# A change to a kernel

A Trainium2 kernel in Tile. Each change is traced through the code before it is run; then its result is given, and at the end why.

## The inputs

From the reference program:

~~~python
D_MODEL = 1024
BATCH = 1
SEQ = 1024
DEPTH = 1
D_CONV = D_MODEL // 2
CONV_WIDTH = 3
D_SSM = D_MODEL // 2
SSM_GROUP_DIM = 16
SSM_GROUPS = D_SSM // SSM_GROUP_DIM
SSM_STATE = 64
SSM_DT_MIN = 1e-3
SSM_DT_MAX = 1e-1
MLA_HEADS = 8
QK_NOPE = 64
QK_ROPE = 32
V_HEAD = 64
Q_LORA = D_MODEL // 4
KV_LORA = D_MODEL // 8
D_ATTN = MLA_HEADS * V_HEAD
ROPE_THETA = 10000.0
Q_BLOCK = 128
N_BRANCHES = 3
IN_MIX = 3 * D_CONV + D_SSM + Q_LORA + KV_LORA + QK_ROPE
N_IN = IN_MIX + N_BRANCHES * D_MODEL
IN_SPLITS = (
    D_CONV,
    2 * D_CONV,
    3 * D_CONV,
    3 * D_CONV + D_SSM,
    3 * D_CONV + D_SSM + Q_LORA,
    3 * D_CONV + D_SSM + Q_LORA + KV_LORA,
    IN_MIX,
    IN_MIX + D_MODEL,
    IN_MIX + 2 * D_MODEL,
)
N_EXPERTS = 32
N_EXPERT_GROUPS = 8
EXPERTS_PER_GROUP = N_EXPERTS // N_EXPERT_GROUPS
TOPK_GROUPS = 1
TOP_K = 2
D_EXPERT = D_MODEL // 4
EXPERT_BLOCK = 128
DEEPNORM_ALPHA = (2 * DEPTH) ** 0.25
DEEPNORM_BETA = (8 * DEPTH) ** -0.25
~~~

The reference program's inputs, by name, type and shape:

~~~text
x: float32 [1, 1024, 1024]
c: float32 [1, 1024]
positions: int32 [1, 1024]
w_ada: float32 [1, 1024, 6144]
b_ada: float32 [1, 6144]
w_in: float32 [1, 1024, 5536]
conv_w: float32 [1, 3, 512]
ssm_a_re: float32 [1, 32, 64]
ssm_a_im: float32 [1, 32, 64]
ssm_b_re: float32 [1, 32, 64, 16]
ssm_b_im: float32 [1, 32, 64, 16]
ssm_c_re: float32 [1, 32, 16, 64]
ssm_c_im: float32 [1, 32, 16, 64]
ssm_d: float32 [1, 512]
ssm_log_dt: float32 [1, 32]
ssm_w_glu: float32 [1, 512, 1024]
q_norm: float32 [1, 256]
w_uq: float32 [1, 256, 768]
kv_norm: float32 [1, 128]
w_uk: float32 [1, 128, 512]
w_uv: float32 [1, 128, 512]
w_up_conv: float32 [1, 512, 1024]
w_up_ssm: float32 [1, 512, 1024]
w_up_attn: float32 [1, 512, 1024]
w_o: float32 [1, 1024, 1024]
ln_g: float32 [1, 2, 1024]
ln_b: float32 [1, 2, 1024]
router_w: float32 [1024, 32]
router_bias: float32 [32]
exp_w1: float32 [1, 32, 1024, 256]
exp_w3: float32 [1, 32, 1024, 256]
exp_w2: float32 [1, 32, 256, 1024]
shared_w1: float32 [1, 1024, 256]
shared_w3: float32 [1, 1024, 256]
shared_w2: float32 [1, 256, 1024]
~~~

## The kernel

This version passes the check below. Parts that the changes do not touch are left out, as marked.

~~~python
import math
from contextlib import ExitStack
import numpy as np
import concourse.bass as bass
import concourse.tile as tile
from concourse import mybir
from concourse.masks import make_identity
F32 = mybir.dt.float32
F32R = mybir.dt.float32r
BF = mybir.dt.bfloat16
I32 = mybir.dt.int32
AF = mybir.ActivationFunctionType
ALU = mybir.AluOpType
AX = mybir.AxisListType
PSUM = bass.MemoryType.PSUM
DRAM = bass.MemoryType.DRAM
D = 1024
S = 1024
NT = S // 128
KT = D // 128
H = 8
DK = 96
E = 32
BLK = 128
MAXB = 2 * S // BLK + E - 1
# ... lines 26 to 31 stand in the diff
RMS_EPS = 1e-6
NEG = -1e30
MAGIC = 1.5 * 2.0 ** 23
def _parts(x, bits):
    out = []
    for _ in range(3):
        e = 2.0 ** (math.floor(math.log2(abs(x))) - bits + 1)
        out.append(math.floor(x / e) * e)
        x -= out[-1]
    return (*out, x)
PIO2 = _parts(math.pi / 2, 8)
INV_FREQ = np.float32(10000.0) ** (-np.arange(0, 32, 2, dtype=np.float32) / np.float32(32))
T_U, T_CQ, T_CKV, T_KR, T_CONV = 0, 4, 6, 7, 8
T_GC, T_GS, T_GA = 20, 28, 36
def bc(ap, axis, n):
    v = ap.unsqueeze(axis)
    shape = list(v.shape)
    shape[axis] = n
    return v.to_broadcast(shape)
class K:
# ... lines 52 to 57 left out
    def ps(self, tag):
        return self.psum.tile([128, 512], F32, name="ps_" + tag, tag=tag, bufs=self.banks[tag])
    def banks_for(self, **banks):
# ... lines 61 to 63 left out
        self.pst_ = self.ctx.enter_context(ExitStack())
        self.psum = self.pst_.enter_context(self.tc.tile_pool(name="psum", bufs=1, space=PSUM, reuse_waits="tile"))
        self.banks = banks
    def load(self, src, n=1024, pool=None):
        t = (pool or self.rawp).tile([128, 1024], F32, name="raw", tag="raw")
        self.nc.sync.dma_start(out=t[:, :n], in_=src)
        return t
    def split_into(self, hi, lo, src, hi_eng="act", lo_eng="dve"):
        nc = self.nc
        if hi_eng == "act":
            nc.scalar.copy(out=hi, in_=src)
        else:
            nc.vector.tensor_copy(out=hi, in_=src)
        e = nc.vector if lo_eng == "dve" else nc.gpsimd
        e.tensor_tensor(out=lo, in0=src, in1=hi.bitcast(F32), op=ALU.subtract)
    def split(self, src, n=1024, **kw):
        hi = self.whip.tile([128, 1024], F32R, name="whi", tag="whi")
        lo = self.whip.tile([128, 1024], F32R, name="wlo", tag="wlo")
        self.split_into(hi[:, :n], lo[:, :n], src[:, :n], **kw)
        return hi, lo
    def mm3(self, ps, wh, wl, xh, xl, first, last):
        mm = self.nc.tensor.matmul
        mm(ps, wl, xh, start=first, stop=False)
        mm(ps, wh, xl, start=False, stop=False)
        mm(ps, wh, xh, start=False, stop=last)
# ... lines 89 to 97 left out
    def proj(self, t, evac):
        raw = self.load(self.a["w_in"][t].rearrange("p k m -> p (k m)"))
        wh, wl = self.split(raw)
        for n in range(2):
            ps = self.ps("mm")
            for k in range(KT):
                self.mm3(ps, wh[:, k * 128:(k + 1) * 128], wl[:, k * 128:(k + 1) * 128],
                         self.hh[k][:, n * 512:(n + 1) * 512], self.hl[k][:, n * 512:(n + 1) * 512],
                         k == 0, k == KT - 1)
            evac(n, ps)
    def build(self):
        with ExitStack() as ctx:
# ... lines 110 to 112 left out
            pool = lambda st, name, **kw: st.enter_context(tc.tile_pool(name=name, bufs=1, reuse_waits="tile", **kw))
            self.dram = ctx.enter_context(tc.tile_pool(name="dram", bufs=1, space=DRAM))
# ... lines 115 to 119 left out
            self.sga, self.mgd = dt("sga", [KT, 128, S]), dt("mgd", [KT, 128, S])
            self.adad = dt("adad", [4, D])
            self.x1d, self.h2d, self.yd = dt("x1d", [S, D]), dt("h2d", [S, D]), dt("yd", [2 * S, D])
            stream, ear, ost, est, wst = (ctx.enter_context(ExitStack()) for _ in range(5))
# ... lines 124 to 148 left out
            for k in range(KT):
                raw = self.load(self.a["w_o"][k])
                self.nc.gpsimd.tensor_tensor(out=raw[:], in0=raw[:], in1=g1[:], op=ALU.mult)
                self.wo.append(self.pair(k))
                self.split_into(self.wo[k][:, 0], self.wo[k][:, 1], raw[:])
# ... lines 154 to 159 left out
            with ExitStack() as st:
                self.banks_for(tr=2, th=1, h=2, y=3)
# ... lines 162 to 166 left out
    def part(self, z, c):
        return self.mgp.tile([128, KT, 256], F32R, name=f"m{z}{c}", tag=f"m{z}{c}")
    def pair(self, n, dt=F32R):
        if isinstance(n, str):
            return self.mgp.tile([128, 2, D], dt, name="q" + n, tag="m" + n)
        return self.wop.tile([128, 2, D], dt, name=f"wo{n}", tag=f"wo{n}")
    def bslot(self, i, dt=F32):
        return self.basep.tile([128, D], dt, name=f"b{i}", tag=f"b{i}")
    def open_stream(self, st, side, raws, parts):
        self.rawp = st.enter_context(self.tc.tile_pool(name="rawp", bufs=raws, side=side, reuse_waits="tile"))
        self.whip = st.enter_context(self.tc.tile_pool(name="whip", bufs=parts, side=side, reuse_waits="tile"))
# ... lines 178 to 185 left out
    def ada_load(self, c, k, pool=None):
        src = self.a["w_ada"][k * 128:(k + 1) * 128, c * D:(c + 1) * D]
        if pool is None:
            return self.load(src)
        w = pool.tile([128, D], F32, name="wada", tag="wada", bufs=6)
        self.nc.sync.dma_start(out=w[:], in_=src)
# ... lines 192 to 199 left out
    def ada_col(self, out, acc, c, rows=128):
        ps = self.ps("mm")
        for j in range(8):
            self.nc.tensor.matmul(ps[:, j:j + 1], acc[:, j * 128:(j + 1) * 128], self.ones[0:rows, 0:1], start=True, stop=True)
        self.nc.vector.tensor_tensor(out=out, in0=ps[:, 0:8], in1=self.bcol[:, c * 8:c * 8 + 8], op=ALU.add)
    def mixer(self):
        tc, nc = self.tc, self.nc
        with ExitStack() as hs:
            hpool = hs.enter_context(tc.tile_pool(name="hpool", bufs=1, reuse_waits="tile"))
            self.hslot = lambda n, k, dt=F32R: hpool.tile([128, S], dt, name=f"{n}{k}", tag=f"{n[:2]}{k}")
            with ExitStack() as st:
                self.sgp = st.enter_context(tc.tile_pool(name="sgp", bufs=1, reuse_waits="tile"))
                self.s5p = st.enter_context(tc.tile_pool(name="s5p", bufs=1, reuse_waits="tile"))
                self.banks_for(mm=4, ss=4)
                with ExitStack() as s2:
                    self.s5t = s2.enter_context(tc.tile_pool(name="s5t", bufs=1, side="right", reuse_waits="tile"))
                    self.adap = s2.enter_context(tc.tile_pool(name="adap", bufs=1, reuse_waits="tile"))
# ... lines 217 to 222 left out
                with tc.tile_pool(name="s5q", bufs=1, reuse_waits="tile") as self.s5q:
                    prep = [self.s5_prep(q) for q in range(2)]
                    self.proj_u()
                    for q in range(4):
                        self.s5_run(q, prep[q])
                        if q < 2:
                            prep.append(self.s5_prep(q + 2))
# ... lines 230 to 232 left out
                with tc.tile_pool(name="qkv", bufs=1, reuse_waits="tile") as self.qkv:
                    self.proj_qkv()
                    self.gates_att(6, KT)
            with ExitStack() as st:
                self.brp = st.enter_context(tc.tile_pool(name="brp", bufs=1, reuse_waits="tile"))
                self.zst = st.enter_context(ExitStack())
                self.zp = self.zst.enter_context(tc.tile_pool(name="zp", bufs=1, side="right", reuse_waits="tile"))
                self.banks_for(mm=4, up=4)
# ... lines 241 to 255 left out
    def front(self):
        tc, nc, a, P = self.tc, self.nc, self.a, self.adap
        v, act = nc.vector, nc.scalar
        cT = P.tile([128, KT], F32, name="cT")
        act.dma_start(out=cT[:], in_=a["c"])
        xs = [self.hslot("hhx", i, F32) for i in range(NT)]
        for i in range(NT):
# ... lines 263 to 265 left out
        self.cond = self.cst.tile([128, KT], F32, name="cond")
        act.activation(out=self.cond[:], in_=cT[:], func=AF.Sigmoid)
        v.tensor_tensor(out=self.cond[:], in0=self.cond[:], in1=cT[:], op=ALU.mult)
        ht = [self.hslot("hlt", k, F32) for k in range(KT)]
        st = P.tile([128, 5, NT], F32, name="lnst")
        for h in range(2):
            hs = slice(4 * h, 4 * h + 4)
# ... lines 273 to 277 left out
            self.rsqrt(st[:, 2, hs], st[:, 1, hs], st[:, 3, hs], LN_EPS)
            v.scalar_tensor_tensor(out=st[:, 4, hs], in0=st[:, 0, hs], scalar=-1.0, in1=st[:, 2, hs], op0=ALU.mult, op1=ALU.mult)
            for i in range(4 * h, 4 * h + 4):
                act.activation(out=xs[i][:], in_=xs[i][:], func=AF.Identity, scale=st[:, 2, i:i + 1], bias=st[:, 4, i:i + 1])
            for k in range(KT):
# ... lines 283 to 287 left out
        pr = [self.ps("mm") for _ in range(2)]
        row, acc = P.tile([1, D], F32, name="arow"), P.tile([128, D], F32, name="acc")
        for k in range(KT):
            w = self.ada_load(0, k, P)
            for n in range(2):
                nc.tensor.matmul(pr[n][0:1, :], self.cond[:, k:k + 1], w[:, n * 512:(n + 1) * 512], start=k == 0, stop=k == KT - 1)
# ... lines 294 to 301 left out
        for k in range(KT):
            t = P.tile([128, S], F32, name="ht", tag="ht", bufs=2)
            act.activation(out=t[:], in_=ht[k][:], func=AF.Identity, scale=col[:, 8 + k:9 + k], bias=col[:, k:k + 1])
            self.hh.append(self.hslot("hh", k))
            self.hl.append(self.hslot("hl", k))
            self.split_into(self.hh[k][:], self.hl[k][:], t[:], hi_eng="dve")
# ... lines 308 to 327 left out
    def sincos(self, sin, cos, x, pool, shape, e):
# ... lines 329 to 334 left out
        src = x
        for part in PIO2:
            e.tensor_scalar(out=p[:], in0=k[:], scalar1=-part, scalar2=None, op0=ALU.mult)
            e.tensor_tensor(out=r[:], in0=src, in1=p[:], op=ALU.add)
            src = r[:]
# ... lines 340 to 376 left out
    def s5_params(self):
        nc, a, P = self.nc, self.a, self.s5p
# ... lines 379 to 389 left out
        nc.scalar.dma_start(out=pos[:], in_=bass.AP(a["positions"].tensor, 0, [[0, 16], [128, 8], [1, 128]]))
# ... lines 391 to 408 left out
        for dst, src in ((csd[0, 0:16], cs[:, 16:]), (csd[0, 16:32], cs[:, 16:]), (csd[1, 0:16], nsn[:]),
                         (csd[1, 16:32], sn[:, 16:])):
            nc.scalar.dma_start(out=dst.rearrange("f (b t) -> (f b) t", b=8), in_=src)
# ... lines 412 to 429 left out
        for i in range(9):
            src, dst = max(0, i - 3), max(0, i - 2)
            s0, s1, d0, d1 = z[:, src, 0], z[:, src, 1], z[:, dst, 0], z[:, dst, 1]
# ... lines 433 to 459 left out
        for g in range(2):
            sl = slice(64 * g, 64 * g + 64)
# ... lines 462 to 467 left out
        nc.gpsimd.affine_select(out=self.dmask[96:128, :], in_=self.dmask[96:128, :], pattern=[[-1, 16]],
                                compare_op=ALU.is_equal, fill=0.0, base=-16, channel_multiplier=1)
# ... lines 470 to 480 left out
    def proj_qkv(self):
# ... lines 482 to 493 left out
        for n in range(2):
            sl = slice(n * 512, (n + 1) * 512)
# ... lines 496 to 508 left out
        def evac(n, ps):
            sl = slice(n * 512, (n + 1) * 512)
# ... lines 511 to 518 left out
    def s5_prep(self, q):
# ... lines 520 to 522 left out
        pr = slice(4 * q, 4 * q + 4)
# ... lines 524 to 571 left out
    def s5_run(self, q, mats):
# ... lines 573 to 607 left out
        py = [self.ps("ss"), self.ps("ss")]
        for g in range(4):
# ... lines 610 to 613 left out
            for z in range(2):
                for h in range(2):
                    sl = slice(64 * h, 64 * h + 64)
# ... lines 617 to 627 left out
    def up(self, src, m, hi, lo, evac):
        if m % 2 == 0:
            raw = self.load(src[m // 2].rearrange("p m k f -> p (m k f)"))
            self.upw = self.split(raw)
        wh, wl = (w[:, (m % 2) * 512:(m % 2 + 1) * 512] for w in self.upw)
        for n in range(2):
            ps = self.ps("up")
            sl = slice(n * 512, (n + 1) * 512)
            for k in range(4):
                ks = slice(k * 128, (k + 1) * 128)
                self.mm3(ps[:], wh[:, ks], wl[:, ks], hi[:, k, sl], lo[:, k, sl], k == 0, k == 3)
            evac(n, ps)
    def gate(self, t, pool=None):
        sg = (pool or self.brp).tile([128, S], F32, name="sg", tag="sg", bufs=2)
        def evac(n, ps):
            self.nc.scalar.activation(out=sg[:, n * 512:(n + 1) * 512], in_=ps[:], func=AF.Sigmoid)
        self.proj(t, evac)
        return sg
    def branches(self):
        nc, P = self.nc, self.brp
        v = nc.vector
        mg = [P.tile([128, S], F32, name=f"mg{m}") for m in range(KT)]
# ... lines 650 to 653 left out
        for t in range(4):
# ... lines 655 to 659 left out
            def evac_c(n, ps, gx=gx):
                sl = slice(2 + n * 512, 2 + (n + 1) * 512)
                v.tensor_tensor(out=gx[:, sl], in0=ps[:], in1=gx[:, sl], op=ALU.mult)
            def evac_b(n, ps, gx=gx, cv=cv, t=t):
                sl = slice(n * 512, (n + 1) * 512)
# ... lines 665 to 670 left out
                self.split_into(ah[:, t, sl], al[:, t, sl], cv[:, sl])
# ... lines 672 to 674 left out
        for m in range(KT):
            sg = self.gate(T_GC + m)
            def evac(n, ps, m=m, sg=sg):
                sl = slice(n * 512, (n + 1) * 512)
# ... lines 679 to 681 left out
        for t in range(4):
# ... lines 683 to 686 left out
            self.split_into(gh[:, t], gl[:, t], g[:], hi_eng="dve")
        z = self.zp.tile([128, 4, S], F32, name="z")
        for t in range(4):
            pv = []
            self.up(self.a["w_glu"], 2 * t, gh, gl, lambda n, ps: pv.append(ps))
            def evac(n, ps, t=t, pv=pv):
                sl = slice(n * 512, (n + 1) * 512)
                nc.scalar.activation(out=z[:, t, sl], in_=ps[:], func=AF.Sigmoid)
# ... lines 695 to 697 left out
        for t in range(4):
            self.split_into(zh[:, t], zl[:, t], z[:, t])
        self.zst.close()
        self.early()
        for m in range(KT):
            sg = self.gate(T_GS + m)
            def evac(n, ps, m=m, sg=sg):
                sl = slice(n * 512, (n + 1) * 512)
# ... lines 706 to 709 left out
    def early(self):
        P = self.ear.enter_context(self.tc.tile_pool(name="earp", bufs=1, side="right", reuse_waits="tile"))
        two = lambda n: [P.tile([128, S], F32R, name=n + z) for z in "hl"]
        self.ukv, self.ckv = two("ukv"), two("ckv")
        for (hi, lo), src in ((self.ukv, self.a["w_ukv"]), (self.ckv, self.cqd[2])):
            self.split_into(hi[:], lo[:], self.load(src)[:])
    def attention(self):
        nc, P, a = self.nc, self.att, self.a
# ... lines 718 to 720 left out
        vh, vl = f("vh", NT, 512, dt=F32R), f("vl", NT, 512, dt=F32R)
        for i in range(NT):
            ps = self.ps("S")
            ts = slice(i * 128, (i + 1) * 128)
            self.mm3(ps[:], ckh[:, ts], ckl[:, ts], ukvh[:, 512:], ukvl[:, 512:], True, True)
            self.split_into(vh[:, i], vl[:, i], ps[:])
# ... lines 727 to 729 left out
        for src, hi, lo in ((a["w_uq"][0].rearrange("p h k m -> p (h k m)"), fl(uqh, 0), fl(uql, 0)),
                            (self.cqd[0], ch[:, 0], cl[:, 0]), (self.cqd[1], ch[:, 1], cl[:, 1]),
                            (a["w_uq"][1].rearrange("p h k m -> p (h k m)"), fl(uqh, 1), fl(uql, 1))):
            self.split_into(hi, lo, self.load(src)[:])
# ... lines 734 to 737 left out
        for i in range(2):
            nc.gpsimd.memset(msk[i][:], 0.0)
            nc.gpsimd.affine_select(out=msk[i][:], in_=msk[i][:], pattern=[[-1, 256]], compare_op=ALU.is_ge,
                                    fill=NEG, base=128 * i, channel_multiplier=1)
# ... lines 742 to 745 left out
        for i in range(2):
            self.split_into(kh[i][64:128, :], kl[i][64:128, :], krt[64:128, :])
        scale = DK ** -0.5
        for h in range(H):
# ... lines 750 to 752 left out
            for n in range(2):
                sl = slice(n * 512, (n + 1) * 512)
                ps = self.ps("G")
                for k in range(2):
                    self.mm3(ps[:], uqh[:, h, k], uql[:, h, k], ch[:, k, sl], cl[:, k, sl], k == 0, k == 1)
                qf = f("qf", 512, tag="qf", bufs=2)
                v.tensor_tensor(out=qf[:], in0=ps[:], in1=tab[:, sl], op=ALU.mult)
                self.split_into(qh[:, sl], ql[:, sl], qf[:], lo_eng="pool")
                ps = self.ps("G")
                self.mm3(ps[0:64, :], ukvh[:, h * 64:(h + 1) * 64], ukvl[:, h * 64:(h + 1) * 64],
                         ckh[:, sl], ckl[:, sl], True, True)
                self.split_into(kh[st][0:64, sl], kl[st][0:64, sl], ps[0:64, :])
            for c in range(4):
# ... lines 766 to 768 left out
                for qi in range(2):
                    qs = slice((2 * c + qi) * 128, (2 * c + qi + 1) * 128)
# ... lines 771 to 773 left out
                    for j, (k0, k1) in enumerate(pieces):
                        ps = self.ps("S")
                        last = k1 == nk
                        self.mm3(ps[:, :k1 - k0], qh[:, qs], ql[:, qs], kh[st][:, k0:k1], kl[st][:, k0:k1], True, not last)
                        if last:
                            pe.matmul(ps[:, nk - 256 - k0:nk - k0], self.identb[:], msk[qi][:], start=False, stop=True)
                        v.tensor_reduce(out=sm[:, j:j + 1], in_=ps[:, :k1 - k0], axis=AX.X, op=ALU.max)
                        pss.append(ps)
# ... lines 782 to 784 left out
                    for j, (k0, k1) in enumerate(pieces):
# ... lines 786 to 791 left out
                    prob.append(p)
                po = self.ps("O")
                rows = slice(0, 64) if st == 0 else slice(64, 128)
                vs = slice(h * 64, (h + 1) * 64) if st == 0 else slice((h - 1) * 64, (h + 1) * 64)
                mo = 64 if st == 0 else 128
                for kp in range(c + 1):
                    pt = self.ps("T")
                    for k2 in range(2):
                        ks = slice((2 * kp + k2) * 128, (2 * kp + k2 + 1) * 128)
                        for qi in range(2):
                            pe.transpose(pt[:, k2 * 256 + qi * 128:k2 * 256 + qi * 128 + 128], prob[qi][:, ks], self.ident[:])
                    ph = f("ph", 512, dt=F32R, tag="ph", bufs=3)
                    pl = f("pl", 512, dt=F32R, tag="pl", bufs=3)
                    self.split_into(ph[:], pl[:], pt[:])
                    for k2 in range(2):
                        kt = 2 * kp + k2
                        xs = slice(k2 * 256, (k2 + 1) * 256)
                        self.mm3(po[0:mo, 0:256], vh[:, kt, vs], vl[:, kt, vs], ph[:, xs], pl[:, xs], kt == 0, kt == 2 * c + 1)
                act.copy(out=self.o[rows, h // 2, c * 256:(c + 1) * 256], in_=po[rows, 0:256])
        self.dump("o", self.o[:])
    def merge(self):
        nc, P = self.nc, self.mrp
        v = nc.vector
        ah, al = P.tile([128, 4, S], F32R, name="oh"), P.tile([128, 4, S], F32R, name="ol")
        for t in range(4):
            self.split_into(ah[:, t], al[:, t], self.o[:, t])
        for m in range(KT):
# ... lines 819 to 822 left out
            def evac(n, ps, m=m, sg=sg, mg=mg):
                sl = slice(n * 512, (n + 1) * 512)
                v.tensor_tensor(out=sg[:, sl], in0=ps[:], in1=sg[:, sl], op=ALU.mult)
                nc.gpsimd.tensor_tensor(out=mg[:, sl], in0=mg[:, sl], in1=sg[:, sl], op=ALU.add)
                for c in range(2 * n, 2 * n + 2):
                    self.split_into(self.mh[c][:, m], self.ml[c][:, m], mg[:, c * 256:(c + 1) * 256])
            self.up(self.a["w_up_attn"], m, ah, al, evac)
        self.dump("mg2", self.mh[0][:].bitcast(F32))
    def row_bc(self, pool, name, src):
        t = pool.tile([128, D], F32, name=name)
        self.nc.scalar.dma_start(out=t[:], in_=src.partition_broadcast(128))
        return t
    def norm_stats(self, xs, st, pool):
# ... lines 836 to 838 left out
        for i, x in enumerate(xs):
# ... lines 840 to 849 left out
    def ffn(self, wst):
        tc, nc, a = self.tc, self.nc, self.a
        P = wst.enter_context(tc.tile_pool(name="shp", bufs=1, reuse_waits="tile"))
        self.router(P)
        self.banks_for(mm=4, tr=2, lg=1, pr=1)
        with tc.tile_pool(name="pst", bufs=1, reuse_waits="tile") as self.pst:
            self.rows = [self.row_bc(self.pst, n, src) for n, src in (
                ("lg", a["ln_g"][0:1, :]), ("lb", a["ln_b"][0:1, :]), ("sc2", self.adad[2:3, :]), ("sh2", self.adad[1:2, :]))]
            nc.gpsimd.tensor_scalar(out=self.rows[2][:], in0=self.rows[2][:], scalar1=1.0, scalar2=None, op0=ALU.add)
            self.th, self.tl = [], []
            self.post(0)
            self.post(1)
            self.logits(P, 0)
            w = [self.shared_w(P, 0, i, [self.bslot(4 + 2 * i + z, F32R)[:] for z in range(2)]) for i in range(2)]
            self.post(2)
            self.logits(P, 1)
            self.post(3)
        if self.stop == "post":
            return
        rst = wst.enter_context(ExitStack())
# ... lines 870 to 879 stand in the diff
                nc.sync.dma_start(out=self.wraw[z][q][:].rearrange("p k n -> p (k n)"), in_=a["exp"][FIRST[z], q])
        for i in range(2):
# ... lines 882 to 890 stand in the diff
            self.dump("idx", self.idx[:])
            self.dump("be", self.be[:])
            for i in range(NT):
                self.dump(f"base{i}", self.base[i][:])
            return
        P = self.ctx.enter_context(tc.tile_pool(name="rt2", bufs=1, side="right", reuse_waits="tile"))
        self.rows2 = [g2, *(self.row_bc(P, n, a[k][1:2, :]) for n, k in (("lg2", "ln_g"), ("lb2", "ln_b")))]
    def router(self, P):
        nc, a = self.nc, self.a
        self.rw = [P.tile([128, KT, E], F32R, name="rw" + z) for z in "hl"]
        raw = P.tile([128, D], F32, name="shraw", tag="shraw")
        nc.sync.dma_start(out=raw[:, :KT * E], in_=a["router_w"].rearrange("p k e -> p (k e)"))
        fl = lambda t: t[:].rearrange("p k e -> p (k e)")
        self.split_into(fl(self.rw[0]), fl(self.rw[1]), raw[:, :KT * E])
        self.rbias = self.rt.tile([128, E], F32, name="rbias")
        nc.scalar.dma_start(out=self.rbias[:], in_=a["router_bias"].partition_broadcast(128))
        self.s = self.rt.tile([128, NT, E], F32, name="s")
        self.h2 = {}
    def post(self, c):
        nc, P, a = self.nc, self.pst, self.a
        v = nc.vector
        lg, lb, sc2, sh2 = self.rows
        for i in (2 * c, 2 * c + 1):
# ... lines 914 to 916 left out
            ts = slice((i % 2) * 128, (i % 2) * 128 + 128)
            for n in range(2):
                ps = self.ps("mm")
                sl = slice(n * 512, (n + 1) * 512)
                for k in range(KT):
                    self.mm3(ps[:], self.mh[c][:, k, ts], self.ml[c][:, k, ts],
                             self.wo[k][:, 0, sl], self.wo[k][:, 1, sl], k == 0, k == KT - 1)
                v.scalar_tensor_tensor(out=r[:, sl], in0=r[:, sl], scalar=ALPHA, in1=ps[:], op0=ALU.mult, op1=ALU.add,
# ... lines 925 to 927 left out
            nc.sync.dma_start(out=self.x1d[i * 128:(i + 1) * 128, :], in_=r[:])
# ... lines 929 to 932 left out
            nc.sync.dma_start(out=self.h2d[i * 128:(i + 1) * 128, :], in_=h2[:])
    def logits(self, P, c):
        nc = self.nc
        v, act, pe = nc.vector, nc.scalar, nc.tensor
        th, tl = self.part("h", c), self.part("l", c)
        self.th.append(th)
        self.tl.append(tl)
        for k in range(0, KT, 2):
            ps = self.ps("tr")
            for k2 in range(2):
                for i in range(2):
                    pe.transpose(ps[:, k2 * 256 + i * 128:k2 * 256 + i * 128 + 128],
                                 self.h2[2 * c + i][:, (k + k2) * 128:(k + k2 + 1) * 128], self.ident[:])
            self.split_into(th[:, k:k + 2], tl[:, k:k + 2], ps[:].rearrange("p (k t) -> p k t", k=2))
        ps = self.ps("lg")
        for k in range(KT):
            self.mm3(ps[0:E, 0:256], self.rw[0][:, k], self.rw[1][:, k], th[:, k], tl[:, k], k == 0, k == KT - 1)
        lt = P.tile([E, 256], F32, name="lt", tag="lt", bufs=1)
        v.tensor_copy(out=lt[:], in_=ps[0:E, 0:256])
        ps = self.ps("lg")
        for i in range(2):
            pe.transpose(ps[:, i * E:(i + 1) * E], lt[:, i * 128:(i + 1) * 128], self.ident[0:E, 0:E])
        act.activation(out=self.s[:, 2 * c:2 * c + 2].rearrange("p i e -> p (i e)"), in_=ps[:, :2 * E], func=AF.Sigmoid)
    def shared_w(self, P, f, w, parts):
        raw = P.tile([128, D], F32, name="shraw", tag="shraw")
# ... lines 958 to 979 stand in the diff
        g2 = self.row_bc(self.rt, "g2", self.adad[3:4, :])
        hh, w2 = [], []
        for f in range(2):
            raw = P.tile([128, D], F32, name="shraw", tag="shraw")
            nc.sync.dma_start(out=raw[:], in_=a["sh2w"][f])
# ... lines 985 to 998 stand in the diff
                sl = slice(n * 512, (n + 1) * 512)
# ... lines 1000 to 1028 stand in the diff
                    self.ex_w(b0, 1, 2, 3)
# ... lines 1030 to 1046 stand in the diff
                                   in_=self.a["exp"][bass.ds(e, 1), q].rearrange("z p n -> (z p) n"))
        self.last_load = d.ins
    def ex_w(self, b, *qs):
        for q in qs:
            if (b, q) in self.ew:
                continue
            tg = "wa" if q < 4 else "wb"
            w = self.ew[b, q] = self.pair(SLOTS[tg][self.turn[tg] % len(SLOTS[tg])])
            self.turn[tg] += 1
            self.split_into(w[:, 0], w[:, 1], self.wraw[b % 2][q // 2][:, q % 2])
    def ex_x(self, b):
        for n in range(2):
            x = self.ex[b, n] = [self.exp.tile([128, 512], F32R, name="x" + z, tag="x" + z, bufs=3) for z in "hl"]
            ps = self.ps("tr")
            for k in range(4):
                self.nc.tensor.transpose(ps[:, k * 128:(k + 1) * 128],
                                         self.xg[b % 2][:, (4 * n + k) * 128:(4 * n + k + 1) * 128], self.ident[:])
            self.split_into(x[0][:], x[1][:], ps[:])
    def ex_up(self, b, ps, n):
        xh, xl = self.ex.pop((b, n))
        for k in range(4 * n, 4 * n + 4):
            w = self.ew[b, k // 2]
            xs, ws = slice((k % 4) * 128, (k % 4) * 128 + 128), slice((k % 2) * 512, (k % 2) * 512 + 512)
            self.mm3(ps[:], xh[:, xs], xl[:, xs], w[:, 0, ws], w[:, 1, ws], k == 0, k == KT - 1)
    def ex_mid(self, b):
        hd = self.eh.pop(b)
        pt = self.ps("th")
        for k in range(2):
            self.nc.tensor.transpose(pt[:, k * 128:(k + 1) * 128], hd[:, k * 128:(k + 1) * 128], self.ident[:])
        self.eh[b] = [self.exp.tile([128, 256], F32R, name="h" + z, tag="h" + z, bufs=1) for z in "hl"]
        self.split_into(self.eh[b][0][:], self.eh[b][1][:], pt[:, :256])
    def ex_down(self, b):
        nc, P = self.nc, self.exp
        hh, hl = self.eh.pop(b)
        w = [self.ew.pop((b, q)) for q in (4, 5)]
        y = P.tile([128, D], F32, name="y", tag="y", bufs=1)
        ps = [self.ps("y") for _ in range(2)]
        for k in range(2):
            ks = slice(k * 128, (k + 1) * 128)
            for n in range(2):
                sl = slice(n * 512, (n + 1) * 512)
                self.mm3(ps[n][:], hh[:, ks], hl[:, ks], w[k][:, 0, sl], w[k][:, 1, sl], k == 0, k == 1)
        for n in range(2):
            nc.scalar.activation(out=y[:, n * 512:(n + 1) * 512], in_=ps[n][:], func=AF.Copy, scale=self.roww[:, b:b + 1])
        nc.gpsimd.indirect_dma_start(out=self.yd[:], in_=y[:], in_offset=None,
                                     out_offset=bass.IndirectOffsetOnAxis(ap=self.idx[:, 1, b:b + 1], axis=0),
                                     bounds_check=2 * S - 1, oob_is_err=False)
    def block(self, b, first, last):
        v, act = self.nc.vector, self.nc.scalar
        if b + 2 < MAXB:
            self.fetch(b + 2)
        self.ex_w(b, 4, 5)
        if b + 2 < MAXB:
            self.fetch_w(b + 2, 2)
        if not last:
            self.ex_w(b + 1, 0)
        ps = self.ps("h")
# ... lines 1104 to 1109 left out
        if not last:
            self.ex_w(b + 1, 1, 2, 3)
        hd = self.eh[b] = self.exp.tile([128, 256], F32, name="hd", tag="hd", bufs=1)
        act.activation(out=hd[:], in_=ps[:, :256], func=AF.Sigmoid)
# ... lines 1114 to 1120 left out
    def final(self, P):
        nc = self.nc
        v, pe = nc.vector, nc.tensor
        (g2, lg, lb), ys = self.rows2, []
        for i in range(NT):
            ys.append([P.tile([128, D], F32, name=f"fy{k}", tag=f"fy{k}", bufs=NT) for k in range(2)])
# ... lines 1127 to 1129 left out
        for i in range(NT):
            if i % 4 == 0:
                st = P.tile([128, 6, 4], F32, name="fst", tag="fst", bufs=2)
                v.memset(st[:, 1], 0.0)
                sts.append(st)
            r = ys[i][0]
            if i % 2 == 0:
                for n in range(2):
                    sl = slice(n * 512, (n + 1) * 512)
# ... lines 1139 to 1141 left out
                    v.tensor_tensor(out=r[:, sl], in0=ps[:], in1=g2[:, sl], op=ALU.mult)
            else:
                nc.gpsimd.tensor_tensor(out=r[:], in0=r[:], in1=ys[i][1][:], op=ALU.add)
                v.tensor_tensor(out=r[:], in0=r[:], in1=g2[:], op=ALU.mult)
            v.scalar_tensor_tensor(out=r[:], in0=r[:], scalar=1.0, in1=self.base[i][:], op0=ALU.mult, op1=ALU.add,
# ... lines 1147 to 1149 left out
        for i in range(NT):
# ... lines 1151 to 1153 left out
class Route:
    def __init__(self, k, P):
        self.k, self.nc, self.P = k, k.nc, P
# ... lines 1157 to 1159 left out
        gp.iota(self.iot[:], pattern=[[1, 128]], base=0, channel_multiplier=0, allow_small_or_imprecise_dtypes=True)
        gp.iota(self.pcol[:], pattern=[[1, 1]], base=0, channel_multiplier=1, allow_small_or_imprecise_dtypes=True)
# ... lines 1162 to 1165 left out
        gp.affine_select(out=self.ltri[:], in_=self.onesb[:], pattern=[[1, 128]], compare_op=ALU.is_gt, fill=0.0, base=0,
# ... lines 1167 to 1171 left out
        self.oh = f("oh", 2, NT, 32)
        self.A, self.Ac = f("A", NT, 32, dt=BF), f("Ac", NT + 1, 32, dt=BF)
        gp.memset(self.Ac[:, 0], 0.0)
        k.wts = f("wts", 2, NT, pool=k.rt)
# ... lines 1176 to 1182 left out
    def red(self, o, x, op):
        self.nc.vector.tensor_reduce(out=o, in_=x, axis=AX.X, op=op)
# ... lines 1185 to 1192 left out
    def pick(self, i0, i1):
        k, pe, tt, red = self.k, self.nc.tensor, self.tt, self.red
        n, sl = i1 - i0, slice(i0, i1)
        f = lambda nm, *sh: self.f(f"{nm}{i0}", *sh)
        s, oh, wts = k.s[:, sl], self.oh[:, :, sl], k.wts[:, :, sl]
        sel = f("sel", n, 32)
        tt(sel[:], s, bc(k.rbias[:], 1, n), ALU.add)
        g4 = sel[:].rearrange("p i (g k) -> p i g k", k=4)
        m1, m2, n1, n2 = (f(x, n, 8) for x in ("m1", "m2", "n1", "n2"))
        tt(m1[:], g4[:, :, :, 0], g4[:, :, :, 1], ALU.max)
        tt(n1[:], g4[:, :, :, 0], g4[:, :, :, 1], ALU.min)
        tt(m2[:], g4[:, :, :, 2], g4[:, :, :, 3], ALU.max)
        tt(n2[:], g4[:, :, :, 2], g4[:, :, :, 3], ALU.min)
        tt(n1[:], n1[:], n2[:], ALU.max)
        tt(n2[:], m1[:], m2[:], ALU.min)
        tt(n1[:], n1[:], n2[:], ALU.max)
        tt(m1[:], m1[:], m2[:], ALU.max)
        tt(m1[:], m1[:], n1[:], ALU.add)
        mx, cand = f("mx", n), f("cand", n, 32)
        self.first(m2[:], m1[:], 8, n1[:], mx[:])
        self.ts(n1[:], m2[:], -NEG, NEG, ALU.mult, ALU.add)
        tt(g4, g4, bc(m2[:], 3, 4), ALU.mult)
        tt(g4, g4, bc(n1[:], 3, 4), ALU.add)
        self.first(oh[:, 0], sel[:], 32, cand[:], mx[:])
        self.nc.vector.scalar_tensor_tensor(out=sel[:], in0=oh[:, 0], scalar=4 * NEG, in1=sel[:], op0=ALU.mult, op1=ALU.add)
        self.first(oh[:, 1], sel[:], 32, cand[:], mx[:])
        tt(self.A[:, sl], oh[:, 0], oh[:, 1], ALU.add)
        for i in range(i0, i1):
            tt(self.Ac[:, i + 1], self.Ac[:, i], self.A[:, i], ALU.add)
        if i1 == NT:
            pe.matmul(self.pr[:, 256:288], self.onesb[:], self.Ac[:, NT], start=True, stop=True)
        for i in range(i0, i1):
            pe.matmul(self.pr[:, i * 32:(i + 1) * 32], self.ltri[:], self.A[:, i], start=True, stop=False)
            pe.matmul(self.pr[:, i * 32:(i + 1) * 32], self.onesb[:], self.Ac[:, i], start=False, stop=True)
        ws = f("ws", 2, n, 32)
        for c in range(2):
            tt(ws[:, c], oh[:, c], s, ALU.mult)
        red(wts, ws[:], ALU.add)
        tt(mx[:], wts[:, 0], wts[:, 1], ALU.add)
        self.nc.vector.reciprocal(out=mx[:], in_=mx[:])
        tt(wts, wts, bc(mx[:], 1, 2), ALU.mult)
    def rows(self):
# ... lines 1235 to 1238 left out
        nb, m, t = f("nb", 32), f("multi", 32), f("tot", 2, 32)
        be, bs = f("bend", 32), f("bst", 32)
        ts(nbi[:], pr[:, 256:288], float(BLK - 1), None, ALU.add)
        ts(nbi[:], nbi[:], 7, None, ALU.arith_shift_right)
        v.tensor_copy(out=nb[:], in_=nbi[:])
        v.scalar_tensor_tensor(out=m[:], in0=nb[:], scalar=2.0, in1=nb[:], op0=ALU.is_ge, op1=ALU.mult)
        v.tensor_tensor_scan(out=t[:, 0], data0=self.one[:], data1=m[:], initial=0.0, op0=ALU.mult, op1=ALU.add)
        tt(m[:], nb[:], m[:], ALU.subtract)
# ... lines 1247 to 1249 left out
        v.scalar_tensor_tensor(out=be[:], in0=nb[:], scalar=2.0, in1=m[:], op0=ALU.is_ge, op1=ALU.mult)
        tt(be[:], be[:], t[:, 1], ALU.add)
        tt(bs[:], be[:], nb[:], ALU.subtract)
# ... lines 1253 to 1256 left out
        k.be = f("be", 2 * MAXB + 1, dt=I32, pool=rt)
        w, par, half, live, ld, jb = (f(n, MAXB) for n in ("ivw", "par", "half", "live", "ldf", "jb"))
        ec, at, isat = f("ec", 2), f("at", MAXB, dt=BF), f("isat", MAXB, dt=BF)
        pi_ = f("pi_", MAXB, dt=I32)
        v.tensor_copy(out=pi_[:], in_=self.iot[:, :MAXB])
        ts(pi_[:], pi_[:], 1, None, ALU.bitwise_and)
        v.tensor_copy(out=par[:], in_=pi_[:])
        tt(half[:], self.iot[:, :MAXB], par[:], ALU.subtract)
# ... lines 1265 to 1267 left out
        ts(w[:], half[:], -2.0, hf[:, 1:2], ALU.mult, ALU.add)
        tt(w[:], w[:], par[:], ALU.mult)
        tt(jb[:], w[:], half[:], ALU.add)
        for z, x in enumerate((bs, be)):
            v.scalar_tensor_tensor(out=m[0:E], in0=x[0:E], scalar=1.0, in1=k.ident[0:E, 0:E], op0=ALU.mult, op1=ALU.mult,
                                   accum_out=ec[0:E, z:z + 1])
        ts(at[0:E], jb[0:E], ec[0:E, 0:1], None, ALU.is_ge)
        v.scalar_tensor_tensor(out=isat[0:E], in0=jb[0:E], scalar=ec[0:E, 1:2], in1=at[0:E], op0=ALU.is_lt, op1=ALU.mult)
        pe.matmul(pr[:, 288:288 + MAXB], self.eid[0:E, :], isat[0:E], start=True, stop=True)
        v.tensor_copy(out=w[:], in_=pr[:, 288:288 + MAXB])
        v.tensor_copy(out=k.be[:, :MAXB], in_=w[:])
        for z in range(2):
            ts(ld[:, z:z + 1], w[:, z:z + 1], float(FIRST[z]), None, ALU.not_equal)
        tt(ld[:, 2:], w[:, 2:], w[:, :-2], ALU.not_equal)
# ... lines 1282 to 1287 stand in the diff
        dst = f("dst", 2, NT)
        tt(cand[:], self.oh[:], bc(rk[:], 1, 2), ALU.mult)
        red(dst[:], cand[:], ALU.add)
        di, dj, dk = f("di", 16, dt=I32), f("dj", 16, dt=I32), f("dk", 16, dt=I32)
        rr, rb, mx2, rbb = f("rr", 16, dt=BF), f("rb", 16), f("mx2", 16), f("rbb", 16, dt=BF)
        v.tensor_copy(out=di[:], in_=dst[:].rearrange("p k i -> p (k i)"))
        ts(dj[:], di[:], BLK - 1, None, ALU.bitwise_and)
        ts(dk[:], di[:], 7, None, ALU.arith_shift_right)
        v.tensor_copy(out=rr[:], in_=dj[:])
        v.tensor_copy(out=rb[:], in_=dk[:])
        ts(mx2[:], rb[:], -4.0, hf[:, 2:3], ALU.mult, ALU.add)
        v.scalar_tensor_tensor(out=mx2[:], in0=rb[:], scalar=hf[:, 0:1], in1=mx2[:], op0=ALU.is_ge, op1=ALU.mult)
        v.scalar_tensor_tensor(out=rbb[:], in0=rb[:], scalar=2.0, in1=mx2[:], op0=ALU.mult, op1=ALU.add)
        R = f("R", 16, 128, dt=BF)
        B = f("B", 16, 6, MAXB, dt=BF)
        wp, wr = f("wp", 3, 16, dt=BF), f("wr", 2, 16)
        src = k.wts[:].rearrange("p k i -> p (k i)")
        for z in range(3):
            gp.tensor_copy(out=wp[:, z], in_=src)
            if z < 2:
                gp.tensor_tensor(out=wr[:, z], in0=src, in1=wp[:, z], op=ALU.subtract)
                src = wr[:, z]
        tt(B[:, :, 0], bc(self.iotb[:, :MAXB], 1, 16), bc(rbb[:], 2, MAXB), ALU.is_equal)
        tt(B[:, :, 1], B[:, :, 0], bc(self.iotb[:, :16], 2, MAXB), ALU.mult)
        ts(B[:, :, 2], B[:, :, 0], self.pcol[:], None, ALU.mult)
        tt(R[:], bc(self.iotb[:], 1, 16), bc(rr[:], 2, 128), ALU.is_equal)
        for z in range(3):
            gp.tensor_tensor(out=B[:, :, 3 + z], in0=B[:, :, 0], in1=bc(wp[:, z], 2, MAXB), op=ALU.mult)
        pi = k.ps("tr")
        n = 3 * MAXB
# ... lines 1318 to 1323 stand in the diff
        pen, u = f("pen", MAXB), f("ivu", MAXB)
        ts(pen[:], iv[:, 0], -float(2 ** 20), float(2 ** 20), ALU.mult, ALU.add)
        tt(pen[:], pen[:], iv[:, 2], ALU.add)
        v.scalar_tensor_tensor(out=u[:], in0=iv[:, 1], scalar=128.0, in1=pen[:], op0=ALU.mult, op1=ALU.add)
        ts(pen[:], iv[:, 1], 8.0, -1024.0, ALU.is_ge, ALU.mult)
        tt(k.idx[:, 0], u[:], pen[:], ALU.add)
        v.tensor_copy(out=k.idx[:, 1], in_=u[:])
        k.roww = f("roww", MAXB, pool=rt)
        ws = f("roww2", MAXB)
# ... lines 1333 to 1338 stand in the diff
    r = {}
    r["x"] = c(g["x"][0])
    r["c"] = c(g["c"][0].reshape(KT, 128).T)
    r["w_ada"] = c(g["w_ada"][0])
    r["b_ada"] = c(g["b_ada"][0].reshape(48, 128).T)
    w = g["w_in"][0]
    cols = []
    for t in range(4):
        cols.append(np.arange(1536 + 128 * t, 1664 + 128 * t))
    for t in range(3):
        cols.append(np.arange(2048 + 128 * t, 2176 + 128 * t))
    kr = np.arange(2432, 2464)
    sw = np.concatenate([kr[16:], kr[:16]])
    cols.append(np.concatenate([sw, sw, kr, kr]))
    for t in range(4):
        for b in range(3):
            cols.append(np.arange(512 * b + 128 * t, 512 * b + 128 * t + 128))
    for t in range(24):
        cols.append(np.arange(2464 + 128 * t, 2592 + 128 * t))
    w = w.reshape(KT, 128, -1)
# ... lines 1359 to 1374 left out
    tiles = lambda w, m: w.reshape(w.shape[0] // 128, 128, -1)[:, :, m * 128:(m + 1) * 128].transpose(1, 0, 2)
    twos = lambda w, order: c(np.stack([np.stack([tiles(w, m) for m in order[i:i + 2]], 1)
                                        for i in range(0, len(order), 2)]))
    for k in ("w_up_conv", "w_up_ssm", "w_up_attn"):
        r[k] = twos(g[k][0], range(KT))
# ... lines 1380 to 1383 left out
    r["w_o"] = c(g["w_o"][0].reshape(KT, 128, D))
    r["ln_g"], r["ln_b"] = c(g["ln_g"][0]), c(g["ln_b"][0])
    r["router_w"] = c(g["router_w"].reshape(KT, 128, E).transpose(1, 0, 2))
    r["router_bias"] = c(g["router_bias"].reshape(1, E))
# ... lines 1388 to 1391 left out
    w13 = w13.reshape(E, 4, 2, 128, 512).transpose(0, 1, 3, 2, 4).reshape(E, 4, 128, 1024)
    ex = np.concatenate([w13, g["exp_w2"][0].reshape(E, 2, 128, D)], 1)
    r["exp"] = c(ex.reshape(E, 3, 2, 128, D).transpose(0, 1, 3, 2, 4).reshape(E, 3, 128, 2 * D))
# ... lines 1395 to 1407 left out
~~~

## The check

Each version is built for the chip and then run in the instruction-level simulator with its race detector on. The run must end, and the outputs must be finite and agree with the reference within bounds. A version can fail by a data race, a semaphore race, a deadlock, NaN or inf, wrong values, a read of memory that it has not written, or a refusal by the build. The simulator fills memory that was never written with NaN and refuses most reads of bytes that still belong to an earlier tile. Tile gives a tile its slot at its first write; tiles of one tag take their slots in the order in which the code first writes them, while other ready work may be reordered; a deadlock over slots is found when the kernel is built. The race detector takes semaphore waits and drains, with what follows from them, as order. Queue order serves between TensorE's matmuls and transposes, except in the row-tile case below; on another engine it does not order a compute instruction's write after an earlier compute instruction's read, whatever the distance. It also counts as data races, when nothing orders them, two engines on one PSUM bank and 32-partition quadrant, reads included; two matmuls from different row tiles of one tiling mode into one bank and quadrant; and two Pool instructions in which different Q7 cores both read or both write the same 16 partitions, the cores being counted from each operand's start partition. A wait on an engine's compute instruction covers its earlier compute instructions. Most reads of SBUF or PSUM bytes last written under another tensor's name are refused, padding included.

## Change 1, to the kernel above

~~~diff
--- before.py
+++ after.py
@@ -26,6 +26,7 @@
 MANUAL = {mybir.EngineType.PE, mybir.EngineType.Activation, mybir.EngineType.DVE}
 FIRST = (0, E - 1)
 SLOTS = {"wa": ["h2", "l2", "h3", "l3", 0, 1], "wb": ["h0", "l0", "h1", "l1"]}
+PROLOGUE = ((0, 0), (0, 1), (0, 2), (0, 3), (1, 0), (1, 1), (), (0, 4, 5), (1, 4, 5))
 STRETCH = (0, 32, 34, 38, MAXB)
 ALPHA = 2.0 ** 0.25
 LN_EPS = 1e-5
@@ -870,10 +871,6 @@
         R = Route(self, rst.enter_context(tc.tile_pool(name="rtp", bufs=1, reuse_waits="tile")))
         self.logits(P, 2)
         R.pick(0, 6)
-        with tc.high_priority():
-            self.logits(P, 3)
-            R.pick(6, 8)
-            R.rows()
         self.wraw = [[self.pair(2 + 3 * z + q, F32) for q in range(3)] for z in range(2)]
         for z in range(2):
             for q in range(3):
@@ -882,9 +879,19 @@
             t = self.pair(i)
             w.append(self.shared_w(P, 1, i, [t[:, z] for z in range(2)]))
         hs = [self.bslot(i) for i in range(2)]
-        for n in range(2):
-            self.shared_up(w, hs, n)
-        g2 = self.shared_down(P, hs)
+        rows = R.rows()
+        with tc.manual_schedule(engines={mybir.EngineType.DVE}):
+            self.logits(P, 3)
+            self.shared_up(w, hs, 0, 0)
+            R.pick(6, 8)
+            self.shared_up(w, hs, 0, 1)
+            next(rows)
+            self.shared_up(w, hs, 1, 0)
+            next(rows)
+            self.exp_start()
+            self.shared_up(w, hs, 1, 1)
+            next(rows)
+            g2 = self.shared_down(P, hs)
         wst.close()
         if self.stop == "shared":
             self.dump("wts", self.wts[:])
@@ -958,22 +965,20 @@
         self.nc.sync.dma_start(out=raw[:], in_=self.a["sh13"][2 * f + w].rearrange("p k m -> p (k m)"))
         self.split_into(parts[0], parts[1], raw[:])
         return parts
-    def shared_up(self, w, hs, n):
+    def shared_up(self, w, hs, n, f):
         v, act = self.nc.vector, self.nc.scalar
-        sl = slice(n * 512, (n + 1) * 512)
-        for f in range(2):
-            pa = []
-            for wh, wl in w[2 * f:2 * f + 2]:
-                ps = self.ps("mm")
-                for c in (2 * n, 2 * n + 1):
-                    for k in range(KT):
-                        ks = slice(k * 128, (k + 1) * 128)
-                        self.mm3(ps[:, (c % 2) * 256:(c % 2) * 256 + 256], wh[:, ks], wl[:, ks],
-                                 self.th[c][:, k], self.tl[c][:, k], k == 0, k == KT - 1)
-                pa.append(ps)
-            act.activation(out=hs[f][:, sl], in_=pa[0][:], func=AF.Sigmoid)
-            v.tensor_tensor(out=hs[f][:, sl], in0=pa[0][:], in1=hs[f][:, sl], op=ALU.mult)
-            v.tensor_tensor(out=hs[f][:, sl], in0=pa[1][:], in1=hs[f][:, sl], op=ALU.mult)
+        sl, pa = slice(n * 512, (n + 1) * 512), []
+        for wh, wl in w[2 * f:2 * f + 2]:
+            ps = self.ps("mm")
+            for c in (2 * n, 2 * n + 1):
+                for k in range(KT):
+                    ks = slice(k * 128, (k + 1) * 128)
+                    self.mm3(ps[:, (c % 2) * 256:(c % 2) * 256 + 256], wh[:, ks], wl[:, ks],
+                             self.th[c][:, k], self.tl[c][:, k], k == 0, k == KT - 1)
+            pa.append(ps)
+        act.activation(out=hs[f][:, sl], in_=pa[0][:], func=AF.Sigmoid)
+        v.tensor_tensor(out=hs[f][:, sl], in0=pa[0][:], in1=hs[f][:, sl], op=ALU.mult)
+        v.tensor_tensor(out=hs[f][:, sl], in0=pa[1][:], in1=hs[f][:, sl], op=ALU.mult)
     def shared_down(self, P, hs):
         nc, a = self.nc, self.a
         v = nc.vector
@@ -985,14 +990,12 @@
             nc.gpsimd.tensor_tensor(out=raw[:], in0=raw[:], in1=g2[:], op=ALU.mult)
             for dst, src, n in ((w2, raw, "hl"[f] + "0"), (hh, hs[f], "hl"[f] + "1")):
                 t = self.pair(n)
-                self.split_into(t[:, 0], t[:, 1], src[:])
+                self.split_into(t[:, 0], t[:, 1], src[:], lo_eng="pool")
                 dst.append(t)
         self.base = []
         for i in range(NT):
-            if i % 2 == 0:
-                x1 = self.pair(i // 2 % 2, F32)
-                nc.sync.dma_start(out=x1[:], in_=self.x1d[i * 128:(i + 2) * 128, :].rearrange("(i p) d -> p i d", p=128))
             base = self.bslot(i)
+            nc.sync.dma_start(out=base[:], in_=self.x1d[i * 128:(i + 1) * 128, :])
             self.base.append(base)
             ts = slice(i * 128, (i + 1) * 128)
             for n in range(2):
@@ -1000,29 +1003,34 @@
                 ps = self.ps("mm")
                 for f in range(2):
                     self.mm3(ps[:], hh[f][:, 0, ts], hh[f][:, 1, ts], w2[f][:, 0, sl], w2[f][:, 1, sl], f == 0, f == 1)
-                v.scalar_tensor_tensor(out=base[:, sl], in0=x1[:, i % 2, sl], scalar=ALPHA, in1=ps[:],
+                v.scalar_tensor_tensor(out=base[:, sl], in0=base[:, sl], scalar=ALPHA, in1=ps[:],
                                        op0=ALU.mult, op1=ALU.add)
+            if PROLOGUE[i]:
+                self.ex_w(*PROLOGUE[i])
+        self.ex_w(*PROLOGUE[NT])
         return g2
+    def exp_start(self):
+        nc = self.nc
+        self.turn = {"wa": 0, "wb": 0}
+        self.ew, self.ex, self.eh = {}, {}, {}
+        self.last_load = None
+        self.nb = nc.values_load(self.be[0:1, 2 * MAXB:2 * MAXB + 1], min_val=0, max_val=MAXB)
+        for b in range(2):
+            self.fetch_reg(b)
+            for q in range(3):
+                self.fetch_w(b, q)
     def experts(self, P):
         tc, nc = self.tc, self.nc
+        self.exp = P
         self.xg = [P.tile([128, D], F32, name=f"xg{i}") for i in range(2)]
-        for x in self.xg:
+        for b, x in enumerate(self.xg):
             nc.gpsimd.memset(x[:], 0.0)
-        self.exp, self.last_load = P, None
-        self.turn = {"wa": 0, "wb": 0}
-        self.ew, self.ex, self.eh = {}, {}, {}
-        nb = nc.values_load(self.be[0:1, 2 * MAXB:2 * MAXB + 1], min_val=0, max_val=MAXB)
-        for b in range(2):
-            self.fetch(b)
-            self.fetch_w(b, 2)
+            self.gather(b)
         with ExitStack() as arms:
             for b0, b1 in zip(STRETCH, STRETCH[1:]):
                 if b0:
-                    arms.enter_context(tc.If(nb > b0))
+                    arms.enter_context(tc.If(self.nb > b0))
                     self.last_load = None
-                else:
-                    self.ex_w(0, *range(6))
-                    self.ex_w(1, 0, 1, 4, 5)
                 with tc.manual_schedule(engines=MANUAL):
                     self.ex_w(b0, 0)
                     self.ex_x(b0)
@@ -1030,17 +1038,21 @@
                     for b in range(b0, b1):
                         self.block(b, b == b0, b == b1 - 1)
     def fetch(self, b):
-        nc = self.nc
         with ExitStack() as st:
             if self.last_load is not None:
                 st.enter_context(self.tc.issue_after(self.last_load))
-            self.reg = (nc.sync.value_load(self.be[0:1, b:b + 1], min_val=0, max_val=E - 1),
-                        nc.sync.value_load(self.be[0:1, MAXB + b:MAXB + b + 1], min_val=0, max_val=1))
+            self.fetch_reg(b)
             for q in range(2):
                 self.fetch_w(b, q)
-        nc.gpsimd.indirect_dma_start(out=self.xg[b % 2][:], out_offset=None, in_=self.h2d[:],
-                                     in_offset=bass.IndirectOffsetOnAxis(ap=self.idx[:, 0, b:b + 1], axis=0),
-                                     bounds_check=S - 1, oob_is_err=False)
+        self.gather(b)
+    def fetch_reg(self, b):
+        sync = self.nc.sync
+        self.reg = (sync.value_load(self.be[0:1, b:b + 1], min_val=0, max_val=E - 1),
+                    sync.value_load(self.be[0:1, MAXB + b:MAXB + b + 1], min_val=0, max_val=1))
+    def gather(self, b):
+        self.nc.gpsimd.indirect_dma_start(out=self.xg[b % 2][:], out_offset=None, in_=self.h2d[:],
+                                          in_offset=bass.IndirectOffsetOnAxis(ap=self.idx[:, 0, b:b + 1], axis=0),
+                                          bounds_check=S - 1, oob_is_err=False)
     def fetch_w(self, b, q):
         e, ld = self.reg
         d = self.nc.sync.dma_start(out=self.wraw[b % 2][q][:].rearrange("p k n -> p (k n)"), cond=ld,
@@ -1282,6 +1294,7 @@
         ts(live[:], self.iot[:, :MAXB], tot, None, ALU.is_lt)
         tt(k.be[:, MAXB:2 * MAXB], ld[:], live[:], ALU.mult)
         v.tensor_copy(out=k.be[:, 2 * MAXB:], in_=tot)
+        yield
         ts(bs[:], bs[:], float(BLK), None, ALU.mult)
         rk, cand = f("rk", NT, 32), f("rkc", 2, NT, 32)
         tt(rk[:], pr[:, 0:256].rearrange("p (i e) -> p i e", i=NT), bc(bs[:], 1, NT), ALU.add)
@@ -1318,6 +1331,7 @@
         for sl in (slice(0, n), slice(n, 2 * n)):
             for i in range(16):
                 pe.matmul(pi[:, sl], R[:, i], B[:, i].rearrange("p z b -> p (z b)")[:, sl], start=i == 0, stop=i == 15)
+        yield
         iv = f("iv", 3, MAXB)
         v.tensor_copy(out=iv[:], in_=pi[:, :n].rearrange("p (z b) -> p z b", z=3))
         k.idx = f("idx", 2, MAXB, dt=I32, pool=rt)
@@ -1333,6 +1347,7 @@
         v.tensor_copy(out=ws[:], in_=pi[:, n:n + MAXB])
         tt(ws[:], pi[:, n + MAXB:n + 2 * MAXB], ws[:], ALU.add)
         tt(k.roww[:], pi[:, n + 2 * MAXB:2 * n], ws[:], ALU.add)
+        yield
 def host(inputs):
     g = {k: np.asarray(v) for k, v in inputs.items()}
     c = np.ascontiguousarray
~~~

### Trace

1. The hunks in order.
- New constant PROLOGUE: nine entries of (block, q...) pairs.
- `ffn`: the `high_priority` block goes. `R.rows()` becomes a generator stepped by three `next` calls. A DVE `manual_schedule` now holds logits(3), pick(6, 8), four `shared_up` calls, `exp_start` and `shared_down`.
- `shared_up`: takes f, two `mm` banks per call.
- `shared_down`: low parts of w2 and hh go to Pool. x1 is loaded straight into `base` (tags b0..b7) instead of wo0/wo1. `ex_w` calls are placed between the tiles.
- `exp_start`: dicts, `nb`, registers, conditional loads into wraw.
- `experts`: memset and gather only. `fetch` is split into `fetch_reg` and `gather`.
- `rows`: three yields.

2. Does the generator run all of its body? `rows = R.rows()` runs nothing. The first `next` runs after pick(6, 8) and reaches the yield after `v.tensor_copy(out=k.be[:, 2 * MAXB:], in_=tot)`. The second goes to the yield behind the `pi` matmuls. The third goes past `k.roww` to the last yield, so no StopIteration is raised. pick(6, 8) has `i1 == NT`, so the `pr[:, 256:288]` totals exist before the first `next` reads them.

3. Who writes what `exp_start` reads? It follows the second `next`. `be[0:1, 94:95]` is the block count (MAXB = 16 + 31 = 47). Columns 0, 1 and 47, 48 are the expert and load flag of blocks 0 and 1. All were written before the first yield, in the `rt` pool, under the name `be`. `idx` does not exist at that moment, but `exp_start` does not read it, and gather now sits in `experts`, after the third `next`. That order is right.

4. Conditional loads. `fetch_reg(0)` then fetch_w(0, 0..2), then the same for 1. Each goes `cond=ld` into wraw[b][q], which the unconditional FIRST loads filled entirely earlier, so a skipped load leaves expert 0 or 31. The WAW between the two DMAs is on tracked tiles wo2..wo7. `e, ld = self.reg` is consumed before the next `fetch_reg` rebinds it. `last_load` is then block 1's q = 2 load, and block(0)'s fetch(2) queues behind that instruction, as in the old version. The old order edge between the loads of block 0 and the register loads of block 1 is gone. Does it carry data? The registers are separate values and the wraw tiles differ, so only an order preference is lost.

5. Slots of the PROLOGUE, by hand. wa turns: i=0 (0,0) h2; i=1 (0,1) l2; i=2 (0,2) h3; i=3 (0,3) l3; i=4 (1,0) pair 0; i=5 (1,1) pair 1. i=6 is empty. wb turns: i=7 (0,4) h0, (0,5) l0; PROLOGUE[8]: (1,4) h1, (1,5) l1. The old calls, `range(6)` then (1; 0,1,4,5), give the same turns: six wa and four wb.

6. Are the former tenants finished in code order? h2, l2, h3, l3 are th/tl of c = 2, 3, last read in shared_up(1, 1), before `shared_down`. Pairs 0 and 1 carry shared_w(1, .), last read there too; x1 no longer takes them. h0 and l0 are w2[0] and w2[1]. At i=7 the matmuls on `w2[f]` are written before `if PROLOGUE[i]`, so their last reader precedes the new tile. h1 and l1 are hh, read last by those same i=7 matmuls, and are taken only after. Each new tile waits on the release of the old one, and every release lies earlier in the code.

7. Could the DVE order close a cycle? DVE follows the code: logits(3) splits, shared_up(0,0), pick, shared_up(0,1), rows, and so on. `mm` has 4 banks: (0,0) takes two, (0,1) two, and (1,0) reuses the first pair, whose last readers are the DVE multiplies of (0,0), earlier in DVE order. `tr` has 2: logits(3) takes four tiles in turn, then `pi` takes one and no other `tr` tile is made before the third phase reads it. `lg` has 1: the transposes follow the `lt` copy. `ex_w` low parts on DVE wait for wraw DMAs, which wait for `be`, an earlier DVE instruction. The DVE part of `values_load` waits for `be` too. Serial code order satisfies every wait, so no cycle appears.

8. `base` as DMA target. bslot(0) and bslot(1) held hs; their last readers are the ACT copy and the Pool subtract into hh, both in code before. b4..b7 held the first shared weights, last read in shared_up(1, 0). `base[:]` is F32 [128, 1024] and the DMA writes all of it from x1d rows i*128, which post() stored for all eight tiles. Then `scalar_tensor_tensor` has in0 = base[:, sl] and in1 = PSUM: one PSUM tensor input, in-place at the same elements. The value is ALPHA * x1 + ps, as before.

9. Pool low parts. `src` is raw or hs, both SBUF; `hi.bitcast(F32)` is SBUF, and the output is SBUF F32R. The Trainium skill's GPSIMD page rules out PSUM, and no operand is there. Does the Q7 warning bite? The Pool multiply writes raw on partitions 0..127 and the subtract reads raw from partition 0, so each core reads only its own 16 partitions. ACT's copy reads raw while Pool reads it too, which is harmless.

10. `shared_up` indexing: w has four entries, w[0:2] for f=0 and w[2:4] for f=1. Calls (0,0), (0,1), (1,0), (1,1) cover both halves of both hs. n=0 uses c = 0, 1, ready before logits(3); n=1 uses c = 2, 3, after it. Each bank holds two sequential groups; c's group ends before c+1 starts, so clearing bits does no harm.

11. The `pr` bank: pick's matmuls for tiles 0..5 precede, those for 6, 7 follow. A start on other columns clears bits, not data, as the Trainium skill's PSUM page states, and each pair of matmuls is adjacent in code. pr[:, 0:256] is read in the second phase, after the 288.. matmul, with its data intact.

12. Later blocks: `ex_w(b0, 0)` and block(0)'s `ex_w(0, 4, 5)` skip present keys; (1,2) takes turn 6, h2, after ex_up(0) in code as before. fetch(2) overwrites wraw[0] after all block 0 splits. memset then gather on each xg is ordered through the tile. Space: `x1` goes, and no new tile is added. The handling of register lifetimes by `values_load` inside the manual block is not printed.

13. Weighing: no fault was met. The riskiest new access is `ex_w(0, 4, 5)` at i=7 writing into the h0/l0 slots of w2; it is closed by standing after the `mm3` line of the last tile. Register handling inside the manual block stays the remaining doubt. The forecast is a pass.

Verdict before the run: it passes the check (chance of passing: 79 in 100).

### Result

The version passed the check.

## Why change 1 passed

A near version deadlocked:

~~~text
DeadlockException: Deadlock detected!
Tile ql0_10193 (needed by I-10194, InstTensorCopy from kernel.py::75) is waiting for a slot of tag 'ml0' of pool 'mgp' (bufs=1); all of that tag's slots are held by ql0_10081.
Tile qh1_10213 (needed by I-10214, InstTensorCopy from kernel.py::75) is waiting for a slot of tag 'mh1' of pool 'mgp' (bufs=1); all of that tag's slots are held by qh1_10075.
Tile qh0_10171 (needed by I-10172, InstTensorCopy from kernel.py::75) is waiting for a slot of tag 'mh0' of pool 'mgp' (bufs=1); all of that tag's slots are held by qh0_10072.
[cut]
~~~

From that version to this one:

~~~diff
--- before.py
+++ after.py
@@ -27,5 +27,5 @@
 FIRST = (0, E - 1)
 SLOTS = {"wa": ["h2", "l2", "h3", "l3", 0, 1], "wb": ["h0", "l0", "h1", "l1"]}
-PROLOGUE = ((0, 0), (0, 1), (0, 2, 3), (1, 4), (0, 4), (0, 5), (1, 5), (1, 0, 1))
+PROLOGUE = ((0, 0), (0, 1), (0, 2), (0, 3), (1, 0), (1, 1), (), (0, 4, 5), (1, 4, 5))
 STRETCH = (0, 32, 34, 38, MAXB)
 ALPHA = 2.0 ** 0.25
@@ -995,8 +995,6 @@
         self.base = []
         for i in range(NT):
-            if i % 2 == 0:
-                x1 = self.pair(i // 2 % 2, F32)
-                nc.sync.dma_start(out=x1[:], in_=self.x1d[i * 128:(i + 2) * 128, :].rearrange("(i p) d -> p i d", p=128))
             base = self.bslot(i)
+            nc.sync.dma_start(out=base[:], in_=self.x1d[i * 128:(i + 1) * 128, :])
             self.base.append(base)
             ts = slice(i * 128, (i + 1) * 128)
@@ -1006,7 +1004,9 @@
                 for f in range(2):
                     self.mm3(ps[:], hh[f][:, 0, ts], hh[f][:, 1, ts], w2[f][:, 0, sl], w2[f][:, 1, sl], f == 0, f == 1)
-                v.scalar_tensor_tensor(out=base[:, sl], in0=x1[:, i % 2, sl], scalar=ALPHA, in1=ps[:],
+                v.scalar_tensor_tensor(out=base[:, sl], in0=base[:, sl], scalar=ALPHA, in1=ps[:],
                                        op0=ALU.mult, op1=ALU.add)
-            self.ex_w(*PROLOGUE[i])
+            if PROLOGUE[i]:
+                self.ex_w(*PROLOGUE[i])
+        self.ex_w(*PROLOGUE[NT])
         return g2
     def exp_start(self):
~~~

The easiest break is a weight split in `shared_down` that takes a slot whose tenant later tiles still read. The `mgp` tags shown have one slot each (bufs=1 in the message). By `"hl"[f] + "0"` and `"hl"[f] + "1"`, h0 and l0 hold `w2`, and h1 and l1 hold `hh`. The `mm3` of all eight tiles reads all four.

The near version's PROLOGUE had (1, 4) at i=3, (0, 4) at i=4, (0, 5) at i=5 and (1, 5) at i=6, which take h0, l0, h1 and l1 by the wb turns. The message names three of these: qh0, ql0 and qh1 wait on older holders.

The likely cycle starts with the copy into h0, which waits for the matmuls of tiles 4 to 7. DVE keeps code order under `manual_schedule`, so its subtract for that split stands before the `scalar_tensor_tensor` of tile 4. Tiles 4 and 5 can fill the four `mm` banks, and tile 6 then needs that DVE instruction.

The passing PROLOGUE puts (0, 4, 5) at i=7, after the last `mm3`, and (1, 4, 5) in `self.ex_w(*PROLOGUE[NT])`. Tiles 4 and 5 take (1, 0) and (1, 1) into pairs 0 and 1. These are free because x1 now loads into `base`. That a slot is given at first write comes from the check's text, and that the older tile still holds it comes from the message; neither states that the release waits for all of the tile's accessors, which is how Tile frees a slot.

On a chip. No chip run of this version is shown, and a pass in the simulator leaves that open.

The trace in hindsight. The forecast was right. Step 6 decided it: it names the tenants of h0, l0, h1 and l1 and puts their last readers before the new splits. Step 5's turns recount correctly.

Step 9 is false in "ACT's copy reads raw while Pool reads it too". The Pool subtract also reads `hi.bitcast(F32)`, which that ACT copy writes, so it follows the copy. The Pool multiply precedes both.

Step 7 asserts "no cycle appears" without running the bank and DVE loop of `shared_down`, and guesses at a DVE part of `values_load`. Step 12's place of `ex_up` rests on left-out lines. The result settles for this check the doubt over register handling inside the manual block.

To carry over. When weight splits are moved between the tiles of a loop on an engine held to code order, list for each split the slot that it takes and check that the slot's last reader in the loop stands before it.
